# A change to a kernel

A Trainium2 kernel in raw Bass. Each change is traced through the code before it is run; then its result is given, and at the end why.

## The inputs

From the reference program:

~~~python
D_MODEL = 1024
BATCH = 1
SEQ = 1024
DEPTH = 2
N_EVEN = (DEPTH + 1) // 2
N_ODD = DEPTH // 2
LRU_WIDTH = 512
LRU_BLOCKS = 8
LRU_BLOCK = LRU_WIDTH // LRU_BLOCKS
LRU_CONV = 4
LRU_C = 8.0
MLA_HEADS = 8
Q_LORA = 256
KV_LORA = 128
QK_NOPE = 64
QK_ROPE = 32
V_HEAD = 64
ROPE_THETA = 10000.0
Q_BLOCK = 128
EVEN_IN = 2 * LRU_WIDTH + Q_LORA + KV_LORA + QK_ROPE
EVEN_MIX = LRU_WIDTH + MLA_HEADS * V_HEAD
M_HEADS = 4
M_QK = 128
M_V = 256
M_CHUNK = 64
GATE_CAP = 15.0
ODD_IN = 2 * M_HEADS * M_QK + 2 * M_HEADS * M_V + 2 * M_HEADS
ODD_MIX = M_HEADS * M_V
D_FF = 2816
FFN_CONV = 3
EPS = 1e-6
kernel_name = "hybrid_rglru_mla_mlstm_convffn"
~~~

The reference program's inputs, by name, type and shape:

~~~text
x: float32 [1, 1024, 1024]
positions: int32 [1, 1024]
e_norm_g: float32 [1, 1024]
e_w_in: float32 [1, 1024, 1440]
e_lru_conv_w: float32 [1, 4, 512]
e_lru_conv_b: float32 [1, 512]
e_lru_w_a: float32 [1, 8, 64, 64]
e_lru_b_a: float32 [1, 8, 64]
e_lru_w_x: float32 [1, 8, 64, 64]
e_lru_b_x: float32 [1, 8, 64]
e_lru_lambda: float32 [1, 512]
e_q_norm_g: float32 [1, 256]
e_w_qb: float32 [1, 256, 768]
e_kv_norm_g: float32 [1, 128]
e_w_kvb: float32 [1, 128, 1024]
e_w_out: float32 [1, 1024, 1024]
o_norm_g: float32 [1, 1024]
o_w_in: float32 [1, 1024, 3080]
o_b_igate: float32 [1, 4]
o_b_fgate: float32 [1, 4]
o_out_norm_g: float32 [1, 1024]
o_w_out: float32 [1, 1024, 1024]
f_norm_g: float32 [2, 1024]
f_w_up: float32 [2, 1024, 5632]
f_conv_w: float32 [2, 3, 5632]
f_conv_b: float32 [2, 5632]
f_w_down: float32 [2, 2816, 1024]
final_norm_g: float32 [1024]
~~~

## The kernel

This version passes the check below. Parts that the changes do not touch are left out, as marked.

~~~python
from contextlib import ExitStack
import numpy as np
import concourse.bass as bass
from concourse import mybir
ALU = mybir.AluOpType
ACT = mybir.ActivationFunctionType
F32 = mybir.dt.float32
F32R = mybir.dt.float32r
I32 = mybir.dt.int32
AX_X = mybir.AxisListType.X
P = 128
D = 1024
S = 1024
HALF = 512
# ... lines 15 to 76 left out
        self.eng, self.sem, self.n, self.shift = eng, sem, 0, 0
# ... lines 78 to 93 left out
def build(nc, wt, xt, pos, par, con, wqb, wkvb, wlru, wg, spill, out):
    with ExitStack() as ctx:
# ... lines 96 to 98 left out
        def sem(name):
            if name not in sems:
                sems[name] = ctx.enter_context(nc.semaphore(name))
            return sems[name]
# ... lines 103 to 142 left out
        ptb = at("ptb", nw + 8 * KB, [P, 2, S])
        opair = at("opair", nw + 16 * KB, [P, TT, P])
        vtok = at("vtok", sh, [P, TT, HEADS * VH])
        rt1 = at("rt1", sh + 32 * KB, [P, S])
        rt2 = at("rt2", sh + 36 * KB, [P, S])
        qf = [at(f"qf{s}", sh + (34 + 4 * s) * KB, [P, HALF]) for s in range(2)]
        kf = at("kf", sh + 53 * KB, [P, S])
        lgs = [lg, at("lg2", sh + 53 * KB, [P, S])]
        k_hi = [at(f"k_hi{n}", off, [P, S], F32R) for n, off in enumerate((0, 16 * KB))]
        k_lo = [at(f"k_lo{n}", off, [P, S], F32R) for n, off in enumerate((4 * KB, 20 * KB))]
        q_hi = [at(f"q_hi{n}", off, [P, S], F32R) for n, off in enumerate((sh + 16 * KB, 32 * KB))]
        q_lo = [at(f"q_lo{n}", off, [P, S], F32R) for n, off in enumerate((sh + 20 * KB, 36 * KB))]
        x0 = sh + 41 * KB
        lat = at("lat", x0, [P, 3, S])
        posi = at("posi", x0, [P, S], I32)
        tab = at("tab", x0 + 16 * KB, [P, S])
        wqb_s = at("wqb_s", x0 + 20 * KB, [P, 2, 1024])
        wlru_s = at("wlru_s", x0 + 20 * KB, [P, LRU_T, 2 * P])
        wlfix = at("wlfix", x0 + 24 * KB, [P, 2, 2 * P])
        wkvb_s = at("wkvb_s", x0 + 28 * KB, [P, 1024])
        lat_hi = at("lat_hi", sh + 24 * KB, [P, 2, S], F32R)
        lat_lo = at("lat_lo", x0, [P, 2, S], F32R)
        wh_hi = at("wh_hi", x0 + 32 * KB, [P, 2, 2 * P], F32R)
        wh_lo = at("wh_lo", x0 + 34 * KB, [P, 2, 2 * P], F32R)
        wk = at("wk", x0 + 36 * KB, [P, 2, NOPE])
        rbc = at("rbc", x0 + 32 * KB, [P, S])
        f1 = sh + 32 * KB
        stage2 = [at("stage2", 28 * KB, [P, 1024]), at("stage3", f1, [P, 1024])]
        h1 = f1 + 4 * KB
        upg = at("upg", h1 + 34 * KB, [P, S + 2])
        upv = at("upv", h1 + 38 * KB + 32, [P, S + 2])
        hs = at("hs", h1, [P, 7, HALF])
        s2_tmp = at("s2_tmp", h1 + 14 * KB, [P, HALF])
        sqf = at("sqf", h1, [P, 2, S])
        accf = at("accf", h1 + 8 * KB, [P, S])
        diagf = at("diagf", h1 + 8 * KB, [P, S])
        u1 = h1 + 16 * KB
        piece_at = ([nw + n * 2 * KB for n in range(10)] + [u1 + n * 2 * KB for n in range(9)]
                    + [8 * KB + n * 2 * KB for n in range(4)] + [24 * KB + n * 2 * KB for n in range(2)])
        pieces = [at(f"piece{n}", off, [P, HALF]) for n, off in enumerate(piece_at)]
        rpieces = [at(f"rpiece{n}", off, [P, HALF], F32R) for n, off in enumerate(piece_at)]
        s3_tmp = pieces[24]
        def act_at(lo, k, half):
            return (72 if lo else 40) * KB + k * 4 * KB + half * 2 * KB
        def eight(k0, half):
            return [act_at(lo, k0 + k, half) for lo in range(2) for k in range(4)]
        free8 = [h1 + 34 * KB + n * 2 * KB for n in range(4)]
        b11_at = eight(0, 0)
        raw_at = {"A12": eight(0, 1) + [f1, f1 + 2 * KB, free8[0]],
                  "A21": eight(4, 1) + free8[1:],
                  "A11": [nw + n * 2 * KB for n in range(10)] + b11_at[:1],
                  "A22": eight(4, 0) + b11_at[1:4]}
        raw = {name: [at(f"{name}_{g}", off, [P, HALF]) for g, off in enumerate(offs)] for name, offs in raw_at.items()}
        d3_tmp = [at(f"d3_tmp{n}", off, [P, HALF]) for n, off in enumerate((u1 + 16 * KB, b11_at[4]))]
        x_early = [at(f"x_early{n}", off, [P, HALF]) for n, off in enumerate(b11_at)]
# ... lines 198 to 203 stand in the diff
            if n == 4:
                return 16 + k
            return 20 + k
        vaug = at("vaug", sh, [P, TT, MH, MVA])
        q1 = sh + 33 * KB
        qT = at("qT", q1, [P, MH, S])
        kT = at("kT", q1 + 16 * KB, [P, MH, S])
        m1 = q1 + 32 * KB
        cst = at("cst", m1, [P, MH, MVA])
        mw = at("mw", m1 + 4 * KB + 256, [P, 2, MH * P])
        ginfo = at("ginfo", m1 + 8 * KB + 256, [P, 640])
        gaT = at("gaT", m1 + 10 * KB + 768, [P, P])
        gAT = at("gAT", m1 + 11 * KB + 256, [P, P])
        gMT = at("gMT", m1 + 11 * KB + 768, [P, P])
        gparts = at("gparts", m1 + 10 * KB + 768, [P, P], F32R)
        wgs = at("wgs", q1 + 20 * KB, [P, KT * P])
        wghi = at("wghi", q1 + 24 * KB, [P, KT * P], F32R)
        grow = xnf[0:16, 1, :]
        junk = at("junk", m1 + 12 * KB + 768, [P, MV])
        gz, gt, gsp, ga, gnb = (ginfo[:, a:b] for a, b in ((0, 64), (64, 128), (128, 160), (160, 192), (192, 224)))
        gex = ginfo[:, 224:256]
        m_row, m_next, ml_row = ginfo[0:1, 256:288], ginfo[0:1, 260:292], ginfo[0:1, 292:324]
        g_exp = ginfo[:, 384:512]
        g_row = ginfo[0:1, 512:576]
        g_last = ginfo[0:32, 576:577]
        g_mcol = ginfo[0:32, 577:578]
        gsel = ginfo[:, 580:620]
        msw = at("msw", nw, [P, 2, MH * P])
        mkw = at("mkw", nw + 4 * KB, [P, 2, MH * P])
        mnum = at("mnum", nw + 8 * KB, [P, MH, MVA])
        mtx = at("mtx", nw + 12 * KB + 256, [P, MH * P], F32R)
        mtmp = at("mtmp", nw + 14 * KB + 256, [P, MVA])
        mhn = at("mhn", nw + 15 * KB + 512, [P, MH, MV])
        identr = at("identr", nw + 19 * KB + 512, [P, P], F32R)
        onesr = at("onesr", 104 * KB + C_TRI * 4, [P, P], F32R)
        masksr = at("masksr", 104 * KB + C_MASKQ * 4, [P, P], F32R)
        assert nw + 19 * KB + 512 + P * 4 <= sh
        ident = cons[:, C_ID:C_ID + P]
        ones = cons[:, C_ONE:C_ONE + P]
        tri = cons[:, C_TRI:C_TRI + P]
        maskq = cons[:, C_MASKQ:C_MASKQ + P]
        masks = cons[:, C_MASKS:C_MASKS + P]
        std, rstd = small[:, 0:8], small[:, 8:16]
        eps = small[:, 16:17]
        lcoef, lexp = small[:, 20:24], small[:, 80:84]
        l0, l1, l2, l3 = small[:, 24:28], small[:, 28:32], small[:, 32:36], small[:, 36:40]
        nmax, rsum, rinv = small[:, 40:42], small[:, 84:88], small[:, 44:46]
        mss, mden, mrd, mt2, msd, mrs, msc = (small[:, 48 + 4 * n:52 + 4 * n] for n in range(7))
        one_col = ones[:, 0:1]
        order = [6, 7, 0, 1, 4, 5, 2, 3]
        turns = [(4, 6, 2), (5, 0, 2), (7, 2, 4)]
        groups_before = [sum(1 if q < 4 else 2 for q in order[:k]) for k in range(TT)]
        group_parity = [g % 2 for g in groups_before]
        first_banks = (7, 4, 2, 3)
        def groups_of(qt):
# ... lines 259 to 274 left out
        LAYER = {"F0": 0, "F1": 1}
# ... lines 276 to 307 left out
        def pair_landed(L, g):
            before = 32 if L == "F0" else 32 + 32 * pairs_on(g % KT) + 16
# ... lines 310 to 333 left out
        def _(sp):
# ... lines 335 to 437 left out
            mlp_loads("F0", T_FFN0, T_L1)
# ... lines 439 to 471 left out
        def _(pool):
            def split(r, landed, hi_count, used, slot=None):
# ... lines 474 to 481 left out
                nc.gpsimd.tensor_tensor(wlo[:, slot, :], stage[:, st, :], whi[:, slot, :].bitcast(F32),
                                        ALU.subtract).then_inc(w_ready, 1)
# ... lines 484 to 489 left out
            def lru_rest(j, hi_count):
                pool.wait_ge(sem("act_hi"), hi_count)
                nc.gpsimd.tensor_tensor(alo[:, j, :], ylru[:, j, :], ahi[:, j, :].bitcast(F32),
                                        ALU.subtract).then_inc(sem("lru_split"), 1)
# ... lines 494 to 498 left out
            def head_lo(h, part, count):
                src, hi, lo = head_part(h, part)
                pool.wait_ge(sem("qk_hi"), count)
                nc.gpsimd.tensor_tensor(lo, src, hi.bitcast(F32), ALU.subtract).then_inc(sem("qk_lo"), 1)
# ... lines 503 to 509 left out
                nc.gpsimd.tensor_tensor(hi, src, one_col[0:QK, :].to_broadcast([QK, HALF]), ALU.mult
                                        ).then_inc(sem("qk_hi"), 1)
                head_lo(h, part, 4 * h + part + 1)
            with pool.Fori(1, T_L0_OUT // RING) as i:
                first_tiles(i)
            split(T_L0_OUT, (T_L0_OUT // STAGE + 1) * 16, T_L0_OUT + 1, T_L0_OUT - RING + 1)
            def weight_rest(h):
                pool.wait_ge(sem("wh_in"), 2 * h)
                nc.gpsimd.tensor_tensor(wh_lo[:, h % 2, :].rearrange("p (n c) -> p n c", n=2),
                                        wqb_s[:, :, h * P:(h + 1) * P],
                                        wh_hi[:, h % 2, :].rearrange("p (n c) -> p n c", n=2).bitcast(F32),
                                        ALU.subtract).then_inc(sem("wh_rest"), 1)
            weight_rest(1)
            for j in range(LRU_T):
                lru_rest(j, j + 1)
            pool.wait_ge(w_ready, T_L0_OUT + 1)
            for n, part in enumerate((2, 3, 1, 0)):
                head_lo(0, part, n + 1)
            for h in range(1, HEADS):
                for part in range(4):
                    head_split(h, part)
                if h + 1 < HEADS:
                    weight_rest(h + 1)
            for t in range(T_L0_OUT + 1, T_L0_OUT + RING):
                if t == T_L0_OUT + 2:
                    pool.wait_ge(sem("scores"), TT * HEADS)
                split(t, (t // STAGE + 1) * 16, t + 1, t - RING + 1)
            first_tiles(T_FFN0 // RING - 1)
            first_tiles(T_FFN0 // RING, (sem("norm_ready"), 2 * KT * (wide_before("F0n") + 1)))
            def last_plain(t0):
                for o in range(RING, PLAIN):
                    t = t0 + o
                    split(t, (t // STAGE + 1) * 16, t + 1, t - 1, plain_slot(o))
            last_plain(T_FFN0)
            def block_rest(L, q, src):
                pool.wait_ge(*counts(L, "b_hi")(q + 1))
                nc.gpsimd.tensor_tensor(block_lo(q), src, block_hi(q).bitcast(F32), ALU.subtract
                                        ).then_inc(sem("b_ready"), 1)
            def up_blocks(L, i):
                a11, a12, a21, a22 = up_quarters(i)
                b_sum, b_ready, q = counts(L, "b_sum"), counts(L, "b_ready"), 7 * i
                pool.wait_ge(*counts(L, f"up_landed{i % 2}")(32 * (i // 2 + 1)))
                if i >= 1:
                    pool.wait_ge(*b_ready(q - 4))
                nc.gpsimd.tensor_tensor(s3_tmp[:, :], a11, a21, ALU.subtract).then_inc(sem("b_sum"), 1)
                pool.wait_ge(*b_sum(4 * i + 1))
                nc.gpsimd.tensor_tensor(a21, a21, a22, ALU.add).then_inc(sem("b_sum"), 1)
                pool.wait_ge(*b_sum(4 * i + 2))
                if i >= 1:
                    pool.wait_ge(*b_ready(q))
                nc.gpsimd.tensor_tensor(s2_tmp[:, :], a21, a11, ALU.subtract).then_inc(sem("b_sum"), 1)
                block_rest(L, q, a11)
                pool.wait_ge(*b_sum(4 * i + 3))
                block_rest(L, q + 1, s2_tmp[:, :])
                pool.wait_ge(*b_ready(q + 2))
# ... lines 565 to 570 stand in the diff
                pool.sem_inc(sem("up_free"), 1)
                pool.wait_ge(*b_sum(4 * i + 4))
                block_rest(L, q + 6, s2_tmp[:, :])
            def mlp_blocks(L, t0, next_split=None):
                pool.wait_ge(w_used, t0 + 2)
                for i in range(SF):
                    up_blocks(L, i)
                for n in range(STEPS):
                    block_rest(L, UPS + n, step_weights(n))
                    if n == 5 * FG:
                        pool.sem_inc(w_hi, 3 * FT - PLAIN)
                        pool.sem_inc(w_ready, 3 * FT - PLAIN)
                    if next_split is not None and n in (5 * FG + 3, 5 * FG + 7):
                        next_split(0 if n == 5 * FG + 3 else 1)
            def l1_split(r):
                split(r, ((T_L1 + r) // STAGE + 1) * 16, T_L1 + r + 1, None)
            mlp_blocks("F0", T_FFN0, l1_split)
            for r in range(2, RING):
                pool.wait_ge(sem("b_used"), BLOCKS)
                if r == RING - 1:
                    pool.wait_ge(sem("norm_ready"), 2 * KT * (wide_before("n1") + 1))
                l1_split(r)
            def second_tiles(i, hold=None):
                for r in range(RING):
                    if hold is not None and r == RING - 1:
                        pool.wait_ge(*hold)
                    split(r, i * 32 + ((T_L1 + r) // STAGE + 1) * 16, i * RING + (T_L1 + r + 1),
                          (i - 1) * RING + (T_L1 + r + 1))
            at_out, at_mlp = (T_L1_OUT - T_L1) // RING, (T_FFN1 - T_L1) // RING
            with pool.Fori(1, at_out) as i:
                second_tiles(i)
            second_tiles(at_out, (sem("L1mix"), 2 * KT))
            for i in range(at_out + 1, at_mlp):
                second_tiles(i)
            second_tiles(at_mlp, (sem("norm_ready"), 2 * KT * (wide_before("F1n") + 1)))
            last_plain(T_FFN1)
            mlp_blocks("F1", T_FFN1)
        def pe_sums(pe, name, s, squares):
            bank = norm_banks[name][s]
            def add(src, first, last):
                for c in range(4):
                    mm = nc.tensor.matmul(ps[:, bank, c:c + 1], src[:, (4 * s + c) * P:(4 * s + c + 1) * P], one_col,
                                          start=first and c == 0, stop=last, skip_group_check=True)
                return mm
            if name in small_norms:
                for k in range(small_norms[name]):
                    pe.wait_ge(sem("norm_sq"), sq_count(name, k, s))
                    mm = add(squares[:, k, :], k == 0, k == small_norms[name] - 1)
            else:
                pe.wait_ge(sem("norm_acc"), acc_count(name, KT - 2, s))
                add(scratch(name)[1], True, False)
                pe.wait_ge(sem("norm_sq"), sq_count(name, KT - 1, s))
                mm = add(squares[:, (KT - 1) % 2, :], False, True)
            mm.then_inc(sem("norm_mean"), 1)
        def pe_spread(pe, name, s, dg):
# ... lines 626 to 647 left out
        def norm_piece(name, n):
            if name in in_hidden:
                k, s = n % KT, n // KT
                return pieces[place(k % 4, 2 * (k // 4) + s)][:, :]
# ... lines 652 to 685 left out
                dve.wait_ge(sem("norm_bc"), nbase(name, "half") + n // KT + 1)
            if n >= 2:
                dve.wait_ge(sem("norm_ready"), nbase(name, "piece") + n - 1)
            nc.vector.scalar_tensor_tensor(out=norm_piece(name, n), in0=hT[:, k, tok], scalar=pcol(gain, k),
                                           in1=ps[:, norm_banks[name][n // KT], :], op0=ALU.mult,
                                           op1=ALU.mult).then_inc(sem("norm_xn"), 1)
        def dve_rest(dve, name, n):
            k, tok = n % KT, halves[n // KT]
            dve.wait_ge(sem("norm_hi"), nbase(name, "piece") + n + 1)
            nc.vector.tensor_tensor(alo[:, k, tok], norm_piece(name, n), ahi[:, k, tok].bitcast(F32),
                                    ALU.subtract).then_inc(sem("norm_ready"), 1)
        def dve_first_pieces(dve, name, gain):
            dve_piece(dve, name, gain, 0)
            dve_piece(dve, name, gain, 1)
            for n in range(2):
                dve_rest(dve, name, n)
        def dve_norm(dve, ch, name, gain):
            for n in range(2, 2 * KT):
                if n >= 4:
                    dve_rest(dve, name, n - 2)
                dve_piece(dve, name, gain, n)
                if n == 5:
                    dve_diagonal(dve, ch, name, 1, scratch(name)[2])
            dve_rest(dve, name, 2 * KT - 2)
            dve_rest(dve, name, 2 * KT - 1)
        def spread_banks(bank):
            return ps[:, bank:bank + 2, :].rearrange("p a b -> p (a b)")
        def product3(bank, wcols, slot, rhs_k, k_first, k_last, tok):
            hi, lo = whi[:, slot, wcols], wlo[:, slot, wcols]
            nc.tensor.matmul(bank, hi, rhs_k[0][:, tok], start=k_first, stop=False)
            nc.tensor.matmul(bank, hi, rhs_k[1][:, tok], start=False, stop=False)
            return nc.tensor.matmul(bank, lo, rhs_k[0][:, tok], start=False, stop=k_last)
        def m_tile(pe, t, slot, banks, evac=None, xn=None):
            pe.wait_ge(w_ready, t + 1)
            for s in range(2):
                if evac is not None:
                    evac(s)
                for k in range(KT):
                    if xn is not None:
                        xn(k, s)
                    mm = product3(ps[:, banks[s], :], slice(k * P, (k + 1) * P), slot,
                                  (ahi[:, k, :], alo[:, k, :]), k == 0, k == KT - 1,
                                  halves[s])
                mm.then_inc(half_done if s == 0 else w_used, 1)
        def normed_tiles(pe, t, name, count=2, sums_at=2, spread_at=5):
            pe.wait_ge(w_ready, t + count)
            for s in range(2):
                for k in range(KT):
                    if s == 0 and k == sums_at:
                        pe_sums(pe, name, 1, scratch(name)[0])
                    if s == 0 and k == spread_at:
                        pe_spread(pe, name, 1, scratch(name)[2])
                    pe.wait_ge(sem("norm_ready"), nbase(name, "piece") + s * KT + k + 1)
                    for n in range(count):
                        mm = product3(ps[:, 2 * n + s, :], slice(k * P, (k + 1) * P), slot_of(t + n),
# ... lines 741 to 750 stand in the diff
            def kept(k0, s):
                return [(ahi[:, k0 + k, halves[s]], alo[:, k0 + k, halves[s]]) for k in range(4)]
            return {"B11": kept(0, 0), "B21": kept(4, 0), "B22": kept(4, 1), "T1": kept(0, 1),
                    "T2": stored(5, 3), "T3": stored(0, 1), "T4": stored(4, 2)}[name]
        def pe_mlp(pe, L, t0, next_norm):
            up_read, dn = counts(L, "up_read"), counts(L, "down_read")
            b_ready, b_used, ev, uv = (counts(L, n) for n in ("b_ready", "b_used", "ev", "uv"))
            def up(n, gv):
                t = t0 + 2 * n + gv
                m_tile(pe, t, plain_slot(2 * n + gv), (2 * gv, 2 * gv + 1),
                       lambda s: pe.wait_ge(*up_read(n * 4 + 2 * gv + s - 3)))
            def product(q, bank, rhs, first):
                pe.wait_ge(*b_ready(q + 1))
                for k, (hi, lo) in enumerate(operand(rhs)):
                    wk = slice(k * P, (k + 1) * P)
                    nc.tensor.matmul(ps[:, bank, :], block_hi(q)[:, wk], hi, start=first and k == 0, stop=False,
                                     skip_group_check=True)
                    nc.tensor.matmul(ps[:, bank, :], block_hi(q)[:, wk], lo, start=False, stop=False,
                                     skip_group_check=True)
                    mm = nc.tensor.matmul(ps[:, bank, :], block_lo(q)[:, wk], hi, start=False, stop=(k == 3),
                                          skip_group_check=True)
                mm.then_inc(sem("b_used"), 1)
            def up_blocks(i):
                q = 7 * i
                if i == 0:
                    pe.wait_ge(*up_read(4 * PF - 2))
                else:
# ... lines 778 to 802 stand in the diff
                    pe.wait_ge(*uv(5 * i + 2))
                    product(q + 4, 2, "T4", False)
                    pe.wait_ge(*ev(2 * i + 1))
                    product(q + 5, 0, "B21", False)
                pe.wait_ge(*uv(5 * i + 3))
                product(q + 6, 3, "B22", False)
            def down_part(n, m):
                p, g = n // FG, n % FG
                hi, lo = x_hi[n % 4][:, :], x_lo[n % 4][:, :]
                wm = slice(m * P, (m + 1) * P)
                bank = ps[:, chain_banks[p][m], :]
                nc.tensor.matmul(bank, block_hi(UPS + n)[:, wm], hi, start=(g == 0 and p in fresh), stop=False,
                                 skip_group_check=True)
                nc.tensor.matmul(bank, block_hi(UPS + n)[:, wm], lo, start=False, stop=False,
                                 skip_group_check=True)
                mm = nc.tensor.matmul(bank, block_lo(UPS + n)[:, wm], hi, start=False, stop=(g == FG - 1),
                                      skip_group_check=True)
                if m == 3:
                    mm.then_inc(sem("b_used"), 1)
                elif g == FG - 1:
                    mm.then_inc(sem("down"), 1)
            def down_operands(n):
                pe.wait_ge(*b_ready(UPS + n + 1))
                pe.wait_ge(*counts(L, "x_lo")(n + 1))
            def down_step(n):
                p, g = n // FG, n % FG
                down_operands(n)
                for m in range(4):
                    if g == 0:
                        if p == 0:
                            pe.wait_ge(*(uv(5 * SF - 1), ev(2 * SF), uv(5 * SF - 1), uv(5 * SF))[m])
                        elif p == 1:
                            pe.wait_ge(*counts(L, "prod")(2 * FT))
                        elif p == 5:
                            pe.wait_ge(*dn(4))
                            if m == 1:
                                pe.wait_ge(sem("norm_acc"), acc_count(next_norm, 3, 0))
                        else:
                            pe.wait_ge(*dn(4 * (p - 1) + m + 1))
                    down_part(n, m)
            def last_steps():
                for m in range(4):
                    for n in range(STEPS - TAIL, STEPS):
                        if m == 0:
                            down_operands(n)
                        down_part(n, m)
            normed_tiles(pe, t0, L + "n")
            for n in range(1, PF):
                for gv in range(2):
                    up(n, gv)
            for i in range(SF):
                up_blocks(i)
            for n in range(STEPS if next_norm != "nf" else STEPS - TAIL):
                down_step(n)
                if n == 5 * FG + 5:
# ... lines 858 to 871 left out
        def act_mlp(act, L, t0, layer, next_norm):
# ... lines 873 to 912 left out
            def round_piece(k, n, dst):
                nc.scalar.copy(dst, pieces[place(k, n)][:, :]).then_inc(sem("t_hi"), 1)
            def t3_hi(k):
                act.wait_ge(sem("t_sum"), t_base(L) + 4 * k + 2)
                round_piece(k, 1, rpieces[place(k, 0)][:, :])
# ... lines 918 to 956 left out
                for n in (4, 5, 6):
                    up_block(q + n)
                if last:
                    operand_hi(0)
                def first_half():
                    act.wait_ge(*b_used(q + (6 if i else 5)))
                    nc.scalar.copy(upg[:, 2:2 + HALF], ps[:, 0, :]).then_inc(sem("ev"), 1)
                if i == 0:
                    first_half()
                next_block(q + 7)
                if i == 0:
                    next_block(q + 8)
                first_tap(f, 1, 0)
                first_tap(f, 1, 1)
                if i:
                    first_half()
                    next_block(q + 8)
                if last:
                    operand_hi(1)
                next_block(q + 9)
                first_tap(f, 0, 0)
                next_block(q + 10)
                if last:
                    operand_hi(2)
                first_tap(f, 0, 1)
            def square(pos, s):
                k = (pos + 4 * s) % KT
                act.wait_ge(*counts(L, "down_read")(out_done_at(k, s)))
                act_square(act, next_norm, pos, s, hT[:, k, :], sq)
            for f in range(2):
                evac(f, 0)
                taps(f, 0)
                for s in range(2):
                    silu(f, s)
                evac(f, 1)
                taps(f, 1)
                for k in range(f, 2 * f + 1):
                    t3_hi(k)
            for k in range(4):
                act.wait_ge(sem("t_sum"), t_base(L) + 4 * k + 3)
                round_piece(k, 3, rpieces[place(k, 5)][:, :])
            t3_hi(3)
            evac(2, 0)
            taps(2, 0)
            act.wait_ge(w_used, t0 + PLAIN - 1)
            for n in range(2):
                up_block(n)
            evac(2, 1)
            for k in range(4):
                act.wait_ge(sem("t_sum"), t_base(L) + 4 * k + 1)
                round_piece(k, 4, ahi[:, k, halves[1]])
            for n in range(2, 4):
                up_block(n)
            for s in range(2):
# ... lines 1011 to 1017 stand in the diff
                up_step(i)
            operand_hi(3)
            for s in range(2):
                silu(FT - 1, s)
            for n in range(4, STEPS):
                p, g = n // FG, n % FG
                operand_hi(n)
                down_block(n)
                if (p, g) == (4, 4):
                    act.wait_ge(*counts(L, "made")(4 * FG))
                if p == 4 and 4 <= g <= 7:
                    square(g - 4, 0)
                if p == 5 and 3 <= g <= 6:
                    square(g + 1, 0)
                if (p, g) == (5, 10):
                    act_std(act, next_norm, 0)
                if p == 6 and 3 <= g <= 10 and next_norm != "nf":
                    act_round(act, next_norm, g - 3)
                if p == 6 and 3 <= g <= 6:
                    square(g - 3, 1)
            for pos in range(4, KT):
                square(pos, 1)
        def final_piece(s, k):
            h = hT[:, k, halves[s]]
            nc.vector.wait_ge(sem("norm_bc"), nbase("nf", "half") + 2 * s + 1)
            nc.vector.scalar_tensor_tensor(out=h, in0=h, scalar=pcol("fin_g", k), in1=ps[:, norm_banks["nf"][s], :],
                                           op0=ALU.mult, op1=ALU.mult).then_inc(sem("fin_ready"), 1)
        def dve_mlp(dve, ch, L, t0, layer, next_norm, gain):
            col = _cols[f"conv{layer}"]
            b_used, b_ready, ev, uv = (counts(L, n) for n in ("b_used", "b_ready", "ev", "uv"))
            def taps(f, gv, s):
                src = upg if gv == 0 else upv
                acc_, a = ps[:, 4 + 2 * gv + s, :], s * HALF
                def w(i):
                    return pars[:, f * 8 + (col + gv * 4 + i):f * 8 + (col + gv * 4 + i) + 1]
                if gv == 0 and f % 2 == 0 and f >= 2 and s == 0:
                    dve.wait_ge(sem("h_out"), 16 * ((FG + 1) * LAYER[L] + f // 2))
                dve.wait_ge(*counts(L, "tap")(tap_count(f, gv, s)))
                ch.link(nc.vector.scalar_tensor_tensor(out=acc_, in0=src[:, a + 1:a + 1 + HALF], scalar=w(1), in1=acc_,
                                                       op0=ALU.mult, op1=ALU.add))
                nc.vector.scalar_tensor_tensor(out=x_at(f, s) if gv == 0 else acc_,
                                               in0=src[:, a + 2:a + 2 + HALF], scalar=w(2), in1=acc_,
                                               op0=ALU.mult, op1=ALU.add).then_inc(sem("conv"), 1)
            def both(f, gv):
                for s in range(2):
                    taps(f, gv, s)
            def prod(f, s):
                dve.wait_ge(*counts(L, "silu")(f * 2 + (1 + s)))
                dve.wait_ge(*counts(L, "conv")(tap_count(f, 1, s)))
                nc.vector.tensor_tensor(x_at(f, s), x_at(f, s), ps[:, 6 + s, :], ALU.mult
                                        ).then_inc(sem("prod"), 1)
            def hidden_sums(g, ns):
                for n in ns:
                    dve.wait_ge(*(counts(L, "prod")(4 * g + 4) if n == 0 else counts(L, "h_sum")(4 * g + n)))
                    out, a, b = ((XT1, X12, X11), (XT3, X22, X12), (XT2, X22, XT1), (XT4, X21, XT2))[n]
                    nc.vector.tensor_tensor(hs[:, out, :], hs[:, a, :], hs[:, b, :], ALU.subtract
                                            ).then_inc(sem("h_sum"), 1)
            def sums(k):
                x11, x12, x21, x22, t1 = (pieces[place(k, n)][:, :] for n in range(5))
                nc.vector.tensor_tensor(t1, x12, x11, ALU.subtract).then_inc(sem("t_sum"), 1)
                dve.wait_ge(sem("t_sum"), t_base(L) + 4 * k + 1)
                nc.vector.tensor_tensor(x12, x22, x12, ALU.subtract).then_inc(sem("t_sum"), 1)
                dve.wait_ge(sem("t_sum"), t_base(L) + 4 * k + 2)
                nc.vector.tensor_tensor(x22, x22, t1, ALU.subtract).then_inc(sem("t_sum"), 1)
                dve.wait_ge(sem("t_sum"), t_base(L) + 4 * k + 3)
                nc.vector.tensor_tensor(x21, x21, x22, ALU.subtract).then_inc(sem("t_sum"), 1)
            def piece_lo(name, k, n, hi, out=None):
                dve.wait_ge(sem("t_hi"), t_count(L, name, k))
                dve.wait_ge(sem("t_sum"), t_base(L) + 4 * k + 4)
                nc.vector.tensor_tensor(rpieces[place(k, n)][:, :] if out is None else out, pieces[place(k, n)][:, :],
                                        hi.bitcast(F32), ALU.subtract).then_inc(sem("t_lo"), 1)
            def t3_lo(k):
                piece_lo("t3", k, 1, rpieces[place(k, 0)][:, :])
            def t2_lo(k):
                piece_lo("t2", k, 3, rpieces[place(k, 5)][:, :])
            def t1_lo(k):
                piece_lo("t1", k, 4, ahi[:, k, halves[1]], alo[:, k, halves[1]])
            def t4_lo(k):
                piece_lo("t4", k, 2, rpieces[place(k, 4)][:, :])
# ... lines 1097 to 1109 left out
            def operand_lo(n):
                dve.wait_ge(*counts(L, "x_hi")(n + 1))
                nc.vector.tensor_tensor(x_lo[n % 4][:, :], x_piece(n), x_hi[n % 4][:, :].bitcast(F32), ALU.subtract
# ... lines 1113 to 1140 left out
                    operand_lo(1)
                if last or i == 0:
                    mix(i, 4)
                    taps(f, 0, 0)
                else:
                    taps(f, 0, 0)
                    mix(i, 4)
                if last:
                    operand_lo(2)
                taps(f, 0, 1)
            def weight_sum(kind, g):
                a11, a12, a21, a22 = (raw[name][g][:, :] for name in ("A11", "A12", "A21", "A22"))
                if kind == "S1":
                    dve.wait_ge(*pair_landed(L, g))
                    out, a, b, op = a21, a21, a22, ALU.add
                elif kind == "S2":
                    dve.wait_ge(*counts(L, "made")(made("S1", g)))
                    dve.wait_ge(*b_ready(UPS + FG + g + 1))
                    out, a, b, op = a11, a21, a11, ALU.subtract
                elif kind == "S4":
                    dve.wait_ge(*counts(L, "made")(made("S2", g)))
                    out, a, b, op = a12, a12, a11, ALU.subtract
                else:
                    if g >= 2:
                        dve.wait_ge(*b_ready(UPS + 3 * FG + g - 1))
                    out, a, b, op = d3_tmp[g % 2][:, :], a22, a11, ALU.subtract
                nc.vector.tensor_tensor(out, a, b, op).then_inc(sem("made"), 1)
            def evacuate(p, m):
                k0, s = targets[p]
                if m < 3:
                    dve.wait_ge(*counts(L, "down")(3 * p + m + 1))
                else:
                    dve.wait_ge(*b_used(UPS + (p + 1) * FG))
                h = hT[:, k0 + m, halves[s]]
                nc.vector.tensor_tensor(h, h, ps[:, chain_banks[p][m], :], ALU.add).then_inc(sem("down_read"), 1)
            for buf in (upg, upv):
                nc.vector.memset(buf[:, 0:2], 0.0).then_inc(sem("zeroed"), 1)
            for f in range(2):
                both(f, 0)
                if f == 1:
                    sums(1)
                both(f, 1)
                for s in range(2):
                    prod(f, s)
                if f == 1:
                    hidden_sums(0, range(4))
                sums(2 * f)
                t3_lo(f)
            dve.wait_ge(w_used, t0 + 2)
            sums(3)
            t3_lo(2)
            for k in range(4):
                t2_lo(k)
            t3_lo(3)
            both(2, 0)
            for k in range(4):
                t1_lo(k)
            both(2, 1)
            for k in range(4):
                t4_lo(k)
            for i in range(SF):
                up_step(i)
            operand_lo(3)
            for s in range(2):
                prod(FT - 1, s)
            for n in range(4, STEPS):
                p, g = n // FG, n % FG
                if p >= 1 and g == 2:
                    for m in range(2):
                        evacuate(p - 1, m)
                operand_lo(n)
                if n < 8:
                    hidden_sums(FG - 1, (n - 4,))
                if p >= 1 and g == 2:
                    for m in range(2, 4):
                        evacuate(p - 1, m)
                for kind, of in sums_at.get(n, ()):
                    weight_sum(kind, of)
                if p == 4 and 6 <= g <= 8:
                    dve_accumulate(dve, next_norm, g - 5, 0)
                if (p, g) == (5, 4):
                    dve.wait_ge(*counts(L, "down_read")(4 * p))
                if p == 5 and 4 <= g <= 6:
                    dve_accumulate(dve, next_norm, g, 0)
                if (p, g) == (6, 0):
                    dve_diagonal(dve, ch, next_norm, 0, diag)
                if p == 6 and 2 <= g <= 10:
                    if next_norm == "nf":
                        if g <= 9:
                            final_piece(0, g - 2)
                    else:
                        if g >= 4:
                            dve_rest(dve, next_norm, g - 4)
                        if g <= 9:
                            dve_piece(dve, next_norm, gain, g - 2)
                if p == 6 and 5 <= g <= 7:
                    dve_accumulate(dve, next_norm, g - 4, 1)
            if next_norm != "nf":
                dve_rest(dve, next_norm, 7)
                for m in range(4):
                    evacuate(6, m)
                    if m >= 2:
                        dve_accumulate(dve, next_norm, m + 2, 1)
                dve_accumulate(dve, next_norm, KT - 2, 1)
            else:
                for m in range(3):
                    evacuate(6, m)
                    if m >= 1:
                        dve_accumulate(dve, next_norm, m + 3, 1)
                dve_accumulate(dve, next_norm, KT - 2, 1)
                evacuate(6, 3)
        out_order = [(0, 0), (1, 0), (2, 0), (0, 1), (1, 1), (2, 1)] + [(m, s) for m in range(3, KT) for s in range(2)]
        out_reuses = {3: 0, 4: 1, 5: 3, 6: 4, 7: 5}
        def out_bank(m):
            return 2 * m if m < 3 else 2 * ((m - 3) % 2)
        def dve_mixed_out(dve, ch, t0, x_count, next_norm, gain):
            hb = half_base(t0)
# ... lines 1258 to 1291 left out
        def _(pe):
# ... lines 1293 to 1513 left out
            pe_mlp(pe, "F0", T_FFN0, "n1")
# ... lines 1515 to 1553 left out
            def first_tiles():
# ... lines 1555 to 1557 left out
                for n in range(3):
                    pe.wait_ge(w_ready, T_L1 + n + 1)
                    if n < 2:
                        pe.wait_ge(*counts("F0", "down_read")(4 * len(steps) - 2 + n))
# ... lines 1562 to 1721 left out
        def _(act):
# ... lines 1723 to 1904 left out
            act_mlp(act, "F0", T_FFN0, 0, "n1")
# ... lines 1906 to 2028 left out
        def _(dve):
# ... lines 2030 to 2061 left out
            def first_rest(r):
                dve.wait_ge(w_hi, r + 1)
                nc.vector.tensor_tensor(wlo[:, r, :], stage[:, r % STAGE, :], whi[:, r, :].bitcast(F32), ALU.subtract
                                        ).then_inc(w_ready, 1)
            def raw_lo(k, s):
                dve.wait_ge(sem("norm_hi"), s * KT + k + 1)
                nc.vector.scalar_tensor_tensor(out=alo[:, k, halves[s]], in0=hT[:, k, halves[s]],
                                               scalar=pcol("e_g", k), in1=ahi[:, k, halves[s]].bitcast(F32),
                                               op0=ALU.mult, op1=ALU.subtract).then_inc(sem("norm_ready"), 1)
# ... lines 2071 to 2092 left out
            def angles():
# ... lines 2094 to 2097 left out
                ch.link(nc.vector.tensor_scalar(posf, posf, MAGIC, MAGIC, ALU.add, ALU.subtract))
# ... lines 2099 to 2230 left out
            def y_lo(p, n):
# ... lines 2232 to 2236 left out
                nc.vector.tensor_tensor(lo, ps[:, 0, 0:blocks * P], hi.bitcast(F32), ALU.subtract
# ... lines 2238 to 2252 left out
            for k in range(2):
                dve.wait_ge(sem("act_hi"), LRU_T + k + 1)
                nc.vector.tensor_tensor(lat_lo[:, k, :], lat[:, k, :], lat_hi[:, k, :].bitcast(F32), ALU.subtract
# ... lines 2256 to 2265 left out
            dve_mlp(dve, ch, "F0", T_FFN0, 0, "n1", "o_g")
# ... lines 2267 to 2277 left out
            nc.vector.tensor_tensor(wg_parts[:, :, 8:16], wg_raw[:, :, 0:8], wg_parts[:, :, 0:8].bitcast(F32),
                                    ALU.subtract).then_inc(sem("wg_split"), 1)
# ... lines 2280 to 2296 left out
            for h in range(MH):
                ch.add(nc.vector.tensor_tensor_scan(m_next[:, h::MH], g_row[:, h:32:MH], g_row[:, 32 + h:64:MH], 0.0,
                                                    ALU.max, ALU.subtract))
# ... lines 2300 to 2307 left out
            nc.vector.tensor_tensor(g_exp[:, 0:32], gz[:, 0:32], m_tok, ALU.subtract)
            nc.vector.tensor_tensor(g_exp[:, 32:64], gnb, m_tok, ALU.subtract)
            nc.vector.tensor_tensor(g_exp[:, 64:96], ga, gz[:, 32:64], ALU.subtract)
            nc.vector.tensor_tensor(g_exp[:, 96:128], gz[:, 0:32], gz[:, 32:64], ALU.subtract
# ... lines 2312 to 2315 left out
            ch.link(nc.vector.tensor_tensor(gparts[32:64, :], gMT[0:32, :], gparts[0:32, :].bitcast(F32),
                                            ALU.subtract))
# ... lines 2318 to 2355 left out
            def mix_lo(m, s):
                dve.wait_ge(sem("L1hi"), s * KT + m + 1)
                nc.vector.tensor_tensor(alo[:, m, halves[s]].rearrange("p (c t) -> p c t", c=4), gated(m, s),
                                        ahi[:, m, halves[s]].bitcast(F32).rearrange("p (c t) -> p c t", c=4),
                                        ALU.subtract).then_inc(sem("L1mix"), 1)
# ... lines 2361 to 2534 left out
~~~

## The check

Each version is built for the chip and then run in the instruction-level simulator with its race detector on. The run must end, and the outputs must be finite and agree with the reference within bounds. A version can fail by a data race, a semaphore race, a deadlock, NaN or inf, wrong values, a read of memory that it has not written, or a refusal by the build. The simulator fills memory that was never written with NaN and refuses most reads of bytes that still belong to an earlier tile. The race detector takes semaphore waits and drains, with what follows from them, as order. Queue order serves between TensorE's matmuls and transposes, except in the row-tile case below; on another engine it does not order a compute instruction's write after an earlier compute instruction's read, whatever the distance. It also counts as data races, when nothing orders them, two engines on one PSUM bank and 32-partition quadrant, reads included; two matmuls from different row tiles of one tiling mode into one bank and quadrant; and two Pool instructions in which different Q7 cores both read or both write the same 16 partitions, the cores being counted from each operand's start partition. A wait on an engine's compute instruction covers its earlier compute instructions. Most reads of SBUF or PSUM bytes last written under another tensor's name are refused, padding included.

## Change 1, to the kernel above

~~~diff
--- before.py
+++ after.py
@@ -198,6 +198,12 @@
         x_late = [at(f"x_late{n}", h1 + n * 2 * KB, [P, HALF]) for n in range(XRING)]
         x_hi = [at(f"x_hi{n}", u1 + n * 4 * KB, [P, HALF], F32R) for n in range(4)]
         x_lo = [at(f"x_lo{n}", u1 + n * 4 * KB + 2 * KB, [P, HALF], F32R) for n in range(4)]
+        def t_base(L):
+            return 0 if L == "F0" else 16
+        def t_count(L, name, k):
+            return t_base(L) + {"t3": k + 1 if k < 3 else 8, "t2": k + 4, "t1": k + 9, "t4": k + 13}[name]
+        def rest_count(L, name, k):
+            return 14 * (t_base(L) // 16) + {"t3": k + 1 if k < 3 else 8, "t2": k + 4, "t1": k + 9, "t4": k + 11}[name]
         def place(k, n):
             if n < 4:
                 return 4 * k + n
@@ -565,6 +571,12 @@
                 nc.gpsimd.tensor_tensor(s2_tmp[:, :], a12, s2_tmp[:, :], ALU.subtract).then_inc(sem("b_sum"), 1)
                 block_rest(L, q + 2, s3_tmp[:, :])
                 block_rest(L, q + 3, a21)
+                if i == 0:
+                    for k in range(2):
+                        pool.wait_ge(sem("t_hi"), t_count(L, "t4", k))
+                        nc.gpsimd.tensor_tensor(rpieces[place(k, 2)][:, :], pieces[place(k, 2)][:, :],
+                                                rpieces[place(k, 4)][:, :].bitcast(F32), ALU.subtract
+                                                ).then_inc(sem("t4_pool"), 1)
                 for n, src in enumerate((a22, a12) if i else (a12, a22)):
                     block_rest(L, q + 4 + n, src)
                 pool.wait_ge(*b_ready(q + 6))
@@ -741,10 +753,6 @@
                                       (ahi[:, k, :], alo[:, k, :]), k == 0, k == KT - 1, halves[s])
                         if k == KT - 1:
                             mm.then_inc(half_done if s == 0 else w_used, 1)
-        def t_base(L):
-            return 0 if L == "F0" else 16
-        def t_count(L, name, k):
-            return t_base(L) + {"t3": k + 1 if k < 3 else 8, "t2": k + 4, "t1": k + 9, "t4": k + 13}[name]
         def operand(name):
             def stored(n_hi, n_lo):
                 return [(rpieces[place(k, n_hi)][:, :], rpieces[place(k, n_lo)][:, :]) for k in range(4)]
@@ -778,25 +786,26 @@
                     pe.wait_ge(*ev(2 * i))
                 product(q, 0, "B11", True)
                 if i == 0:
-                    pe.wait_ge(sem("t_lo"), t_count(L, "t2", 3))
+                    pe.wait_ge(sem("t_lo"), rest_count(L, "t2", 3))
                 else:
                     pe.wait_ge(*uv(5 * i - 4))
                 product(q + 1, 1, "T2", True)
                 if i == 0:
                     pe.wait_ge(*up_read(4 * PF))
-                    pe.wait_ge(sem("t_lo"), t_count(L, "t3", 3))
+                    pe.wait_ge(sem("t_lo"), rest_count(L, "t3", 3))
                 else:
                     pe.wait_ge(*uv(5 * i - 1))
                 product(q + 2, 2, "T3", True)
                 if i == 0:
-                    pe.wait_ge(sem("t_lo"), t_count(L, "t1", 3))
+                    pe.wait_ge(sem("t_lo"), rest_count(L, "t1", 3))
                 else:
                     pe.wait_ge(*uv(5 * i))
                 product(q + 3, 3, "T1", True)
                 if i == 0:
                     pe.wait_ge(*ev(1))
                     product(4, 0, "B21", False)
-                    pe.wait_ge(sem("t_lo"), t_count(L, "t4", 3))
+                    pe.wait_ge(sem("t_lo"), rest_count(L, "t4", 3))
+                    pe.wait_ge(sem("t4_pool"), 2 * (t_base(L) // 16 + 1))
                     pe.wait_ge(*uv(2))
                     product(5, 2, "T4", False)
                 else:
@@ -1011,7 +1020,7 @@
                 silu(2, s)
             taps(2, 1)
             for k in range(4):
-                act.wait_ge(sem("t_lo"), t_count(L, "t1", k))
+                act.wait_ge(sem("t_lo"), rest_count(L, "t1", k))
                 act.wait_ge(sem("t_sum"), t_base(L) + 4 * k + 4)
                 round_piece(k, 2, rpieces[place(k, 4)][:, :])
             for i in range(SF):
~~~

### Trace

1. The hunks in diff order.
   - Hunk 1 moves `t_base` and `t_count` up to stand before `place`. It adds `rest_count(L, name, k)` = 14 per layer plus an offset (t3: k+1 or 8, t2: k+4, t1: k+9, t4: k+11).
   - Hunk 2 adds, in Pool's `up_blocks` at i == 0, two subtractions for k = 0, 1. They go into `rpieces[place(k, 2)]`, wait on `t_hi`, and increment a new semaphore `t4_pool`.
   - Hunk 3 removes the old definitions of `t_base` and `t_count`.
   - Hunk 4 changes PE's `t_lo` waits from `t_count` to `rest_count` and adds `pe.wait_ge(sem("t4_pool"), 2 * (t_base(L) // 16 + 1))`.
   - Hunk 5 changes ACT's wait before the T4 rounding to `rest_count(L, "t1", k)`.
   - No hunk falls after ACT's line 1020, so `dve_mlp` is unchanged.

2. Names. `t_base` and `t_count` now stand inside `build` before `place`. They use nothing but their arguments and, in `t_count`, `t_base`. Pool's code calls them later, as do `t3_hi`, `piece_lo` and `operand`'s users. Nothing is undefined, and `sem("t4_pool")` is created on first use. The move closes.

3. Operands of the new Pool instruction. `place(k, 2)` is 4k+2, so k = 0 gives piece 2 and k = 1 gives piece 6. `place(k, 4)` is 16+k by `if n == 4: return 16 + k`, giving pieces 16 and 17. `piece_at` puts all of these in SBUF: piece 2 at nw + 4 KB, piece 6 at nw + 12 KB, and pieces 16 and 17 at u1 + 12 KB and u1 + 14 KB. All are [128, 512] at 4 bytes per element. GpSimd may read and write SBUF, and the operand form is that of `block_rest`. The op is legal. Each Q7 core works on its own 16 partitions, with all operands starting at partition 0, so the neighbouring Pool instructions raise no cross-core overlap.

4. Is the source complete when Pool reads it? Pool waits `t_hi` >= `t_count("F0", "t4", 0)` = 13, then 14. ACT issues `round_piece(k, 2, rpieces[place(k, 4)])` after `t_lo` >= 9+k and `t_sum` >= 4k+4. The t_hi order is t3 (1, 2, 3), t2 (4 to 7), t3 of k = 3 (8), t1 (9 to 12), t4 (13 to 16). Count 13 is therefore ACT's T4 rounding for k = 0, whose own wait covers the DVE sums on pieces 2 and 3. Pool's read of X21 − X22' and of the high part follows its producers. This part is ordered.

5. Can Pool's waits lock up? Pool has finished `block_rest(L, 3, a21)`, which needs `b_hi` 4 from ACT's `for n in range(2, 4): up_block(n)`. That comes earlier in ACT's program than the T4 roundings. The roundings wait for `t_lo` 9 to 12, that is DVE's `t1_lo`, which needs only `t_hi` 9 to 12 and `t_sum`. No printed wait leads back to Pool's blocks 4 to 6, so no cycle shows. ACT's `up_block` and part of `up_step` are left out.

6. Who else computes the T4 remainder? `dve_mlp` still reads `for k in range(4): t4_lo(k)`. `t4_lo(k)` is `piece_lo("t4", k, 2, rpieces[place(k, 4)][:, :])`. With `out` None it writes `rpieces[place(k, n)][:, :]`, reading `pieces[place(k, n)][:, :]`, with n = 2. For k = 0 DVE reads and writes piece 2 in place. For k = 1 it does so on piece 6. These are exactly the bytes Pool now reads and writes.

7. Does anything order the two?
   - DVE at k = 0 waits `t_hi` >= 13 and `t_sum` >= 4. Pool at k = 0 waits `t_hi` >= 13. Both follow the same ACT rounding, and neither waits on the other.
   - For DVE before Pool, Pool would need a wait on `t_lo` >= 13 or on something derived from it. Its earlier waits in `up_blocks` are `b_hi` up to 4, `b_sum`, `up_landed` and its own `b_ready`. The `b_hi` counts come from ACT work issued before the T4 roundings, hence from work that never depended on `t4_lo`.
   - ACT's roundings wait only for `t_lo` up to 12. For k = 1, `t_hi` 14 comes from ACT after `t_lo` 10, which again precedes `t4_lo(0)`'s increment to 13.
   - For Pool before DVE, DVE would need a wait on `t4_pool` or on later Pool work, direct or through another engine, and only PE waits on `t4_pool`.
   - DVE's preceding instructions, `both(2, 1)`, wait on `tap` and, for gv == 1, on nothing from Pool.
   - The left-out lines 1097 to 1109 lie between the definitions of `t4_lo` and `operand_lo`. They cannot add a wait inside the printed `piece_lo` or in the printed loop that calls it.

   Result: two engines both read and write piece 2, and then piece 6, with no order either way. This is a data race.

8. What values would come out? If one engine finishes first, the other subtracts the high part a second time: (x − hi) − hi is about −hi. The T4 operand's low part is then as large as the operand, and product 5 is wrong. The second reader would also read `pieces` bytes last written under the `rpieces` name, which the check refuses. Both are consequences of the same unordered pair.

9. The counters. `rest_count` assumes 14 increments per layer, but DVE still makes 16.
   - In F0 PE waits t2: 7, t3: 8, t1: 12, t4: 14. DVE's t4 increments are 13 to 16, so 14 covers k = 0, 1 only. PE's product 5 reads rpieces 10 and 14 (k = 2, 3), whose writers give 15 and 16. Does `pe.wait_ge(*uv(2))` cover them? It stands for a DVE mix in `up_step(0)`, whose lines are left out. If it is that DVE increment, it comes after `t4_lo(3)`, and a wait on an engine's compute instruction covers its earlier compute instructions. That likely closes for F0.
   - In F1 the base is 14 while the count enters at 16. `rest_count("F1", "t2", 3)` = 21 is met at the fifth remainder, when DVE has done t3 of k = 0, 1, 2 and t2 of k = 0, 1 only. PE may then read T2's low parts of k = 2, 3 too early. This second fault arises in the later layer.

10. PE's `t4_pool` wait: 2 in F0 and 4 in F1, with Pool giving 2 per layer. The count agrees and is the only increment source. PE's reads follow Pool, but this does not touch the Pool/DVE pair.

11. Weighing. The earliest fault is in F0. Pool's new subtraction and the still present `t4_lo(0)` both rewrite piece 2 after the same `t_hi` 13. They are unordered on every schedule, and the same holds for piece 6. The name refusal and the wrong T4 values depend on which engine comes first, and the F1 count shift comes later. The forecast is a data race, with a refused read under the other name as the nearest alternative.

Verdict before the run: it fails with a data race (chance of passing: 2 in 100).

### Result

The version read memory that it had not written, or went out of bounds.

~~~text
RuntimeError: Attempt to read data for sbuf tensor piece2_115 (id: 73) accessed memory that's potentially conflicting with
  - rpiece2_140 (line 110, 
~~~

## Trying a fix

Steps 6 to 8 found this. The message's piece2_115 is the source of a T4 remainder, rpiece2_140 the conflicting in-place result: Pool and t4_lo(0) both make it. The cut text names no engine. DVE must leave k = 0, 1 to Pool, which also mends step 9's counts.

~~~diff
--- before.py
+++ after.py
@@ -1206,5 +1206,5 @@
                 t1_lo(k)
             both(2, 1)
-            for k in range(4):
+            for k in range(2, 4):
                 t4_lo(k)
             for i in range(SF):
~~~

Pieces 2 and 6 now have one rewriter, Pool; DVE keeps 10 and 14. DVE gives 12 + 2 = 14 increments of t_lo per layer, so T4 ends at 14 and 28, as rest_count says. PE also waits for t4_pool at 2 and 4. No cycle shows in the printed waits. The remaining risk is a left-out line that counts t_lo by 16, or one that relied on Pool's old order; both seem unlikely. Chance of passing: 88 in 100.

The patched version passed the check.

The pass confirms that with k = 0, 1 left to Pool the kernel runs and its values agree; it was not run on a chip. The patch cures the fault, adds no order and gives up no part of the change. The forecast's "one rewriter, Pool" holds only for the T4 remainders: DVE's `sums(k)` also writes pieces 2 and 6, earlier. That no left-out line counts `t_lo` by 16 was a guess.

## Why change 1 failed

The deciding rule comes from the check's text: most reads of SBUF or PSUM bytes last written under another tensor's name are refused. Before the change, `t4_lo(k)` was the only T4 remainder subtraction over these bytes. It ran once for each k in a layer, on DVE, after the sums and after ACT's rounding, so its own in-place write came after its read under the old name.

A chip would be harmed (not run): by the code's arithmetic a second subtraction that reads the first one's result leaves (x − hi) − hi, and then product "T4" is wrong.

The trace in hindsight. Step 11 went wrong in its ranking. It said the "name refusal and the wrong T4 values depend on which engine comes first". They do not. Pool and DVE have the same source and destination names, so in either order the later one reads under the old name. Only an overlap in which both read before either write lands would escape. Step 8 had already found the refused read, but its last sentence is false: the refusal and the wrong values come from doing the subtraction twice, not from the missing order, and a wait between the two engines would leave both. The refused read deserved to rank above the data race. The missing order that step 7 found is real in the code, but no run reported it as a race.

Step 9's second fault is sound arithmetic: "F1" `rest_count` of "t2", k = 3, is 21, while "F0" had already given 16, so the wait passes at the fifth remainder. The patched version does not have it, since DVE then gives 14 per layer. No run showed this fault.

To carry over. When an in-place step that reads one tensor name and writes another is given to a second engine, check that the first engine's loop was shortened. If both copies remain, the later one reads bytes under the old name in either order, unless both read before either writes, so weigh the refused read ahead of the race.
